# A change to a kernel

A Trainium2 kernel in raw Bass. Each change is traced through the code before it is run; then its result is given, and at the end why.

## The inputs

From the reference program:

~~~python
D_MODEL = 1024
BATCH = 1
SEQ = 256
DEPTH = 2
GRID_W = 64
CTX_LEN = 256
ROPE_BASE = 10000.0
EPS = 1e-6
N_MOD = 6
N_EVEN = (DEPTH + 1) // 2
N_ODD = DEPTH // 2
ATTN_BLK = 128
CONV_W = 4
CONV_PAD = (2, 1)
MLA_HEADS = 8
MLA_NOPE = 64
MLA_ROPE = 32
MLA_QK = MLA_NOPE + MLA_ROPE
MLA_V = 64
MLA_Q_RANK = 384
MLA_KV_RANK = 256
LRU_WIDTH = 512
LRU_BLOCKS = 8
LRU_BLOCK_DIM = LRU_WIDTH // LRU_BLOCKS
LRU_C = 8.0
AB_IN = MLA_Q_RANK + MLA_KV_RANK + MLA_ROPE + 2 * LRU_WIDTH
AB_OUT = MLA_HEADS * MLA_V + LRU_WIDTH
SWA_HEADS = 8
SWA_KV_HEADS = 2
SWA_HD = 64
WINDOW = 128
SSD_HEADS = 8
SSD_HD = 64
SSD_INNER = SSD_HEADS * SSD_HD
SSD_STATE = 128
SSD_GROUPS = 2
SSD_CHUNK = 128
SSD_CONV_DIM = SSD_INNER + 2 * SSD_GROUPS * SSD_STATE
CD_IN = SWA_HEADS * SWA_HD + 2 * SWA_KV_HEADS * SWA_HD + SSD_INNER + SSD_CONV_DIM + 2 * SSD_HEADS
CD_OUT = SWA_HEADS * SWA_HD + SSD_INNER
N_EXPERTS = 32
N_GROUPS = 4
EXPERTS_PER_GROUP = N_EXPERTS // N_GROUPS
TOP_K = 2
~~~

The reference program's inputs, by name, type and shape:

~~~text
x: float32 [1, 256, 1024]
c: float32 [1, 1024]
ctx: float32 [1, 256, 1024]
c_ctx: float32 [1024]
ada_w: float32 [2, 1024, 6144]
ada_b: float32 [2, 6144]
norm1_g: float32 [2, 1024]
norm2_g: float32 [2, 1024]
ab_w_in: float32 [1, 1024, 1696]
ab_w_out: float32 [1, 1024, 1024]
mla_q_norm_g: float32 [1, 384]
mla_w_q_up: float32 [1, 384, 768]
mla_kv_norm_g: float32 [1, 256]
mla_w_kv_up: float32 [1, 256, 1024]
mla_q_head_g: float32 [1, 96]
mla_k_head_g: float32 [1, 96]
lru_conv_w: float32 [1, 4, 512]
lru_conv_b: float32 [1, 512]
lru_w_a: float32 [1, 2, 8, 64, 64]
lru_b_a: float32 [1, 2, 512]
lru_w_x: float32 [1, 2, 8, 64, 64]
lru_b_x: float32 [1, 2, 512]
lru_lambda: float32 [1, 2, 512]
cd_w_in: float32 [1, 1024, 2320]
cd_w_out: float32 [1, 1024, 1024]
swa_q_head_g: float32 [1, 64]
swa_k_head_g: float32 [1, 64]
swa_sink: float32 [1, 8]
ssd_conv_w: float32 [1, 4, 1024]
ssd_conv_b: float32 [1, 1024]
ssd_a_log: float32 [1, 2, 8]
ssd_dt_bias: float32 [1, 2, 8]
ssd_d: float32 [1, 2, 8]
ssd_norm_g: float32 [1, 512]
router_w: float32 [1024, 32]
router_b: float32 [32]
moe_w_gate: float32 [2, 32, 1024, 512]
moe_w_up: float32 [2, 32, 1024, 512]
moe_w_down: float32 [2, 32, 512, 1024]
~~~

## The kernel

This version passes the check below. Parts that the changes do not touch are left out, as marked.

~~~python
import numpy as np
from contextlib import ExitStack
import concourse.bass as bass
from concourse import mybir
F32 = mybir.dt.float32
I32 = mybir.dt.int32
U32 = mybir.dt.uint32
ALU = mybir.AluOpType
ACT = mybir.ActivationFunctionType
AX = mybir.AxisListType
P = 128
D = 1024
KC = D // P
SEQ = 256
NT = 4
LT = SEQ // P
T = NT * P
NMOD = 6
EPS = 1e-6
BANK = 512
QR, KVR, RP = 384, 256, 32
NH, NOPE, QK, VD = 8, 64, 96, 64
LRU = 512
TM = QR + KVR + RP
HD = 64
KVH = 2
ST = 128
NE, NG, EPG, TOPK, DE = 32, 4, 8, 2, 512
# ... lines 29 to 35 left out
        self.engine, self.sem, self.n = engine, sem, 0
    def step(self, ins):
        self.n += 1
        ins.then_inc(self.sem, 1)
        self.engine.wait_ge(self.sem, self.n)
    def go(self, ins):
        self.n += 1
        ins.then_inc(self.sem, 1)
    def wait(self):
        self.engine.wait_ge(self.sem, self.n)
def cut(region, offset, *dims):
    n = int(np.prod(dims))
    flat = region[:, offset:offset + n]
    if len(dims) == 1:
        return flat
    names = "abcd"[:len(dims)]
    spec = f"p ({' '.join(names)}) -> p {' '.join(names)}"
    return flat.rearrange(spec, **{k: v for k, v in zip(names[1:], dims[1:])})
class Core:
    def __init__(self, nc, ctx, ins, outs):
# ... lines 56 to 59 left out
        self.ring = [sb("ring0", 12288), sb("ring1", 12288)]
        self.x_flat = sb("x", NT * D)
        self.h_flat = sb("h", NT * D)
        self.ht_flat = sb("ht", NT * D)
        self.scr = sb("scratch", 15360)
        self.x = cut(self.x_flat, 0, NT, D)
        self.h = cut(self.h_flat, 0, NT, D)
        self.ht = cut(self.ht_flat, 0, KC, T)
        self.ident = sb("ident", P)
        self.cols_ab = sb("cols_ab", 49)
        self.cols_cd = sb("cols_cd", 44)
        self.stat = sb("stat", 184)
# ... lines 72 to 74 left out
        self.ps = [ctx.enter_context(nc.psum_tensor(f"bank{b}", [P, BANK], F32)) for b in range(8)]
        self.mod = nc.dram_tensor("mod", [2, 2 * NMOD * D], F32).ap()
        self.sorted_out = nc.dram_tensor("sorted_out", [(MAXB[0] + 1) * MB, D], F32).ap()
        self.act_chain = Chain(nc.scalar, self.sem("act_chain"))
        self.dve_chain = Chain(nc.vector, self.sem("dve_chain"))
# ... lines 80 to 92 left out
    def bank(self, b, *dims):
        return cut(self.ps[b], 0, *dims)
class Modulation:
    CH = NMOD * D // BANK
    Q = P // 32
# ... lines 98 to 101 left out
        self.ring = [cut(r, at, KC, BANK) for r, at in ring]
        self.scales = [a for a, (_, ch) in enumerate(self.chunks) if ch // 2 % 3 == 1]
        self.bias = tables[:, 0:self.n * P]
# ... lines 105 to 112 left out
        step, v = self.c.dve_chain.step, self.c.nc.vector
# ... lines 114 to 118 left out
        layer, ch = self.chunks[a]
# ... lines 120 to 142 left out
    def finish(self, a, bank, done):
        v = self.c.nc.vector
        part = self.bias[:, a * P:(a + 1) * P]
        last = v.tensor_tensor(part, self.c.ps[bank][:, 0:P], part, ALU.add)
        if a in self.scales:
            self.c.dve_chain.step(last)
            g = self.scales.index(a)
            last = v.scalar_tensor_tensor(part, part, 1.0, self.gain[:, g * P:(g + 1) * P], ALU.add, ALU.mult)
        last.then_inc(done, 1)
# ... lines 152 to 177 left out
    w_in = [c.sem(f"ada_w_in{a}") for a in range(md.n)]
    cond = cut(c.ht_flat, 0, 2, KC)
    product, row_done, stored = c.sem("ada_product"), c.sem("ada_row_done"), c.sem("mod_stored")
# ... lines 181 to 226 left out
    at = (layer * NMOD + slot) * D
    return c.mod[stream, at:at + n * D].partition_broadcast(P)
def norm_stage(c, layer, half, tiles, prefetch=None, at=0):
# ... lines 230 to 232 left out
    ss = c.stat[:, 0:NT]
    n = len(tiles)
    mod_in, sums, mean, root, h_ready, turned, ht_ready = (
        c.sem(x) for x in ("mod_in", "square_sums", "mean_ready", "root_ready", "h_ready", "h_turned", "ht_ready"))
# ... lines 237 to 277 left out
def load_chunk(c, sp, w_dram, w_in, chunk_of, ch):
    c0, n = chunk_of[ch]
    sp.dma_start(cut(c.ring[1], (ch % 3) * KC * BANK, KC, n),
                 w_dram.rearrange("o (p k) n -> p (o k) n", k=KC)[:, :, c0:c0 + n]).then_inc(w_in[ch % 3], 16)
def softplus_head(c, x, e):
    nc, step = c.nc, c.dve_chain.step
# ... lines 284 to 286 left out
    nc, step = c.nc, c.dve_chain.step
# ... lines 288 to 298 left out
def row_bcast(ap, n=P):
    return ap[0].partition_broadcast(n)
def conv_channels(c, dst, src, m, w_cols, b_col, width):
    nc, step = c.nc, c.dve_chain.step
# ... lines 303 to 311 left out
    nc, step = c.nc, c.dve_chain.step
# ... lines 313 to 320 left out
    nc, step = c.nc, c.dve_chain.step
    v = w.rearrange("p h (a two f) -> p h a two f", a=2, two=2)
    x1, x2 = v[:, :, :, 0, :], v[:, :, :, 1, :]
    cb = cos.unsqueeze(1).to_broadcast([P, heads, 2, f])
# ... lines 325 to 347 left out
        self.sp = [c.scr[:, 15272 + 8 * j:15280 + 8 * j] for j in range(3)]
# ... lines 349 to 356 left out
        self.work = [c.scr[:, 2688 + j * NH * QK:2688 + (j + 1) * NH * QK] for j in range(2)]
        self.sq = c.ring[1][:, 8704:8704 + NH * QK]
# ... lines 359 to 362 left out
def project_lru_stage(c, m, w_in):
    nc, i = c.nc, c.i
    S = c.sem
    cb = c.cols_ab
    NB = 4
    units = [(0, j, m.xrp[:, j, :, 2:2 + SEQ]) for j in range(4)]
# ... lines 369 to 372 left out
    product, out_a, out_v = S("proj_product"), S("proj_copied_act"), S("proj_copied_dve")
# ... lines 374 to 377 left out
        S(x) for x in ("log_a_ready", "tanh_ready", "a_ready", "root_in_ready", "root_ready", "lru_gate_gelu"))
    def copied(engine, u):
        if u in by_vector:
            engine.wait_ge(out_v, u - by_vector[0] + 1)
        else:
            engine.wait_ge(out_a, u + 1 if u < by_vector[0] else u + 1 - len(by_vector))
    def source(u):
        dst = units[u][2]
        src = c.ps[u % NB][:, 0:int(np.prod(dst.shape[1:]))]
# ... lines 387 to 407 left out
            def project(u):
                ch, idx, _ = units[u]
                if idx == 0:
                    pe.wait_ge(w_in[ch % 3], 16 * (ch // 3 + 1))
                if u >= NB:
                    copied(pe, u - NB)
                w = cut(c.ring[1], (ch % 3) * KC * BANK, KC, CHUNKS_AB[ch][1])
                for k in range(KC):
                    if ch % 2:
                        lhs, rhs = c.ht[:, k, idx * P:(idx + 1) * P], w[:, k, :]
                    else:
                        lhs, rhs = w[:, k, idx * P:(idx + 1) * P], c.ht[:, k, :]
                    last = nc.tensor.matmul(c.ps[u % NB][:, 0:rhs.shape[1]], lhs, rhs, start=k == 0, stop=k == KC - 1)
                last.then_inc(product, 1)
# ... lines 422 to 439 left out
            def copy_out(u):
                act.wait_ge(product, u + 1)
                nc.scalar.activation(units[u][2], source(u), ACT.Copy).then_inc(out_a, 1)
# ... lines 443 to 470 left out
            def copy_out(u):
                dve.wait_ge(product, u + 1)
                v.tensor_copy(units[u][2], source(u)).then_inc(out_v, 1)
            def decay(d):
                a, gi, _, _, _ = m.lru[d]
                dve.wait_ge(gated, 8 * (d + 1))
                for j in range(4):
                    v.tensor_scalar(a[:, j, :], a[:, j, :], m.lam[:, 4 * d + j:4 * d + j + 1], None, ALU.mult).then_inc(log_a, 1)
                step(v.tensor_tensor(gi[:, :, :], gi[:, :, :], m.xc[:, :, :], ALU.mult))
# ... lines 480 to 529 left out
def mla_stage(c, m, md):
    nc, i = c.nc, c.i
    S = c.sem
    lat_sum, lat_mean, lat_root, lat_norm, lat_turned, cq_t, ckv_t = (
        S(x) for x in ("latent_sums", "latent_mean", "latent_root", "latent_normed", "latent_turned", "cq_turned_copied", "ckv_turned_copied"))
    up, up_out, mean_r, root_r, head_ready, head_turned, head_copied = (
        S(x) for x in ("up_product", "up_copied", "head_mean", "head_root", "head_ready", "head_turned", "head_t_copied"))
# ... lines 537 to 541 left out
    ss = c.stat[:, 8:16]
# ... lines 543 to 550 left out
    with nc.Block() as block:
# ... lines 552 to 583 left out
            def project(n):
                t = n % NT
                if n >= 2:
                    pe.wait_ge(up_out, n - 1)
                for q, b in enumerate(up_banks(n)):
                    if n < NT:
                        for k in range(QR // P):
                            last = nc.tensor.matmul(c.ps[b][:, 0:4 * QK], m.cqt[:, k, t * P:(t + 1) * P],
                                                    m.wq[:, k, q * 4 * QK:(q + 1) * 4 * QK], start=k == 0, stop=k == QR // P - 1)
                    else:
                        for k in range(KVR // P):
                            last = nc.tensor.matmul(c.ps[b][:], m.ckvt[:, k, t * P:(t + 1) * P],
                                                    m.wkv[:, k, q * BANK:(q + 1) * BANK], start=k == 0, stop=k == KVR // P - 1)
                last.then_inc(up, 1)
# ... lines 598 to 615 left out
        def _(act):
            for t in range(NT):
                c.act_chain.step(nc.scalar.activation(m.junk, m.tm[:, t, 0:QR], ACT.Square, accum_out=lat[:, t:t + 1]))
                c.act_chain.step(nc.scalar.activation(m.junk[:, 0:KVR], m.tm[:, t, QR:QR + KVR], ACT.Square,
                                                      accum_out=lat[:, NT + t:NT + t + 1]))
# ... lines 621 to 626 left out
            def copy_up(n):
# ... lines 628 to 631 left out
                for q, b in enumerate(up_banks(n)):
                    if n < NT:
                        last = nc.scalar.activation(m.work[n % 2][:, q * 4 * QK:(q + 1) * 4 * QK], c.ps[b][:, 0:4 * QK], ACT.Copy)
                    else:
                        src = c.bank(b, 4, NOPE + VD)
# ... lines 637 to 641 left out
            def root(n):
# ... lines 643 to 691 left out
def attention_stage(c, units, qt, kt, v_of, scale, dst_t, p, pt, width, sink=None, mask=None, sp_work=None, md=None):
    nc = c.nc
    n = len(units)
    scored, masked, nmax_r, exp_r, p_ready, turned, pt_ready, product, out_r = (
# ... lines 696 to 706 left out
    with nc.Block() as block:
# ... lines 708 to 770 left out
        def _(act):
            def exponential(u):
# ... lines 773 to 777 left out
                nc.scalar.activation(p[:, s, k0 * P:T], c.ps[s][:, k0 * P:T], ACT.Exp, bias=nm[s], scale=scale,
                                     accum_out=rs[s]).then_inc(exp_r, 1)
# ... lines 780 to 792 left out
        def _(dve):
# ... lines 794 to 813 left out
            def copy_out(u):
                h, t, _ = units[u]
                dve.wait_ge(product, u + 1)
                r = slice((h % 2) * 64, (h % 2) * 64 + 64)
                nc.vector.tensor_copy(dst_t[r, h // 2, t * P:(t + 1) * P], c.ps[5 + u % 2][r, 0:P]).then_inc(out_r, 1)
# ... lines 819 to 841 left out
def output_stage(c, layer, tiles, wo, halves, free, sp_work=None, pool_work=None):
    nc = c.nc
    gate_in, product, taken = c.sem("out_gate_in"), c.sem("out_product"), c.sem("out_added")
# ... lines 845 to 847 left out
    units = [(t, q) for t in tiles for q in range(2)]
    with nc.Block() as block:
# ... lines 850 to 860 left out
        def _(pe):
            for u, (t, q) in enumerate(units):
                if u >= 4:
                    pe.wait_ge(taken, u - 3)
                for k in range(KC):
                    src = halves[k // 4][:, k % 4, t * P:(t + 1) * P]
# ... lines 867 to 869 left out
        def _(dve):
            dve.wait_ge(gate_in, 16 * len(streams))
            for u, (t, q) in enumerate(units):
                dve.wait_ge(product, u + 1)
                cols = slice(q * BANK, (q + 1) * BANK)
# ... lines 875 to 892 left out
        self.before = cut(c.scr, 320, 2, P)
# ... lines 894 to 916 left out
        self.eps = c.scr[:, 1948:1949]
        self.part = c.scr[:, 2448:2448 + T]
        self.pairs = cut(c.scr, 2448, 2, nt, NE)
# ... lines 920 to 931 left out
def front_stage(c, m, tiles):
    nc, nt = c.nc, m.nt
    S = c.sem
    cols_in, rows_in, eps_set, means, roots, scaled, turned, ht_ready, h_ready = (
        S(x) for x in ("mod_columns_in", "mod_rows_in", "eps_set", "square_means", "roots_ready", "roots_spread", "x_turned", "ht_ready", "h_ready"))
    part_logits, part_copied, logits, scored, chosen, ranked, stacked = (
        S(x) for x in ("part_logits", "part_copied", "router_logits", "router_scores", "experts_chosen", "ranks", "ident_stacked"))
    compared, load_ranks, placed, sums_ready = (S(x) for x in ("loads_compared", "load_ranks", "experts_placed", "places_summed"))
    streams = range(nt // LT)
    ss = c.stat[:, 0:NT]
# ... lines 942 to 944 left out
    with nc.Block() as block:
        @block.sync
        def _(sp):
            at = (m.layer * NMOD + 3) * D
# ... lines 949 to 958 left out
        def _(act):
# ... lines 960 to 968 left out
            for s in streams:
                for b in range(4):
                    act.wait_ge(turned, 4 * s + b + 1)
                    for k in (2 * b, 2 * b + 1):
                        last = nc.scalar.activation(c.ht[:, k, s * W:(s + 1) * W], c.bank(4 + b, 2, W)[:, k % 2, :], ACT.Identity,
                                                    bias=m.modcol[:, s, 0, k:k + 1], scale=m.modcol[:, s, 1, k:k + 1])
# ... lines 975 to 979 left out
            nc.scalar.activation(m.sc[:, 0:nt, :], c.bank(1, 16, NE)[:, 0:nt, :], ACT.Sigmoid).then_inc(scored, 1)
        @block.tensor
        def _(pe):
# ... lines 983 to 1018 left out
            nc.tensor.matmul(c.bank(6, 3, NE), m.before[0:NE, 1, :], m.sums[0:NE, :, :], start=True, stop=True).then_inc(sums_ready, 1)
        @block.vector
        def _(dve):
            step, go, wait, v = c.dve_chain.step, c.dve_chain.go, c.dve_chain.wait, nc.vector
            v.memset(m.eps, EPS).then_inc(eps_set, 1)
            v.tensor_reduce(m.stack, c.ident[:].rearrange("p (q e) -> p e q", e=MB), AX.X, ALU.add).then_inc(stacked, 1)
            for s in streams:
# ... lines 1026 to 1028 left out
                for t in range(s * LT, (s + 1) * LT):
                    v.tensor_scalar(m.diag[:, t, :], c.ident[:], ss[:, t:t + 1], None, ALU.mult).then_inc(scaled, 1)
# ... lines 1031 to 1040 left out
            wait()
# ... lines 1042 to 1045 left out
            wait()
# ... lines 1047 to 1054 left out
            wait()
# ... lines 1056 to 1058 left out
            wait()
            for t in range(nt):
                go(v.max_index(m.which[:, t, :], m.best[:, t, :], m.gs[:, t, :]))
            wait()
# ... lines 1063 to 1070 left out
            wait()
            for t in range(nt):
                go(v.max_index(m.which[:, t, :], m.best[:, t, :], m.bi[:, t, :]))
            wait()
# ... lines 1075 to 1099 left out
            wait()
# ... lines 1101 to 1109 left out
            wait()
# ... lines 1111 to 1115 left out
def load_matrix(c, m, sp, e, j, name):
    at = slice(e, e + 1) if isinstance(e, int) else bass.ds(e, 1)
    if name == "moe_w_down":
        dst, src, done = m.down[j], c.i[name].rearrange("l e (p k) n -> l p e (k n)", k=DE // P), m.down_in[j]
    else:
        dst, src, done = m.gu[j][:, int(name == "moe_w_up")], c.i[name].rearrange("l e (p k) n -> l p e (k n)", k=KC), m.gu_in[j]
    sp.dma_start(dst.rearrange("p k n -> p (k n)"), src[m.layer][:, at, :].rearrange("p e n -> p (e n)")).then_inc(done, 16)
# ... lines 1123 to 1128 left out
def load_router(c, m, sp):
    sp.dma_start(m.rw, c.i["router_w"].rearrange("(p k) e -> p k e", k=KC)).then_inc(m.small_in, 16)
    sp.dma_start(m.rb, c.i["router_b"].partition_broadcast(P)).then_inc(m.small_in, 16)
    sp.dma_start(m.count, c.i["count"]).then_inc(m.small_in, 16)
    sp.dma_start(m.before, c.i["before"].rearrange("p (a b) -> p a b", a=2)).then_inc(m.small_in, 16)
def experts_stage(c, m):
    nc, nt = c.nc, m.nt
    S = c.sem
    gathered, xt_ready, gu_product, silu_r, hm_ready, hmt_ready, y_product, y_copied = (
        S(x) for x in ("rows_gathered", "rows_turned", "gate_up_product", "silu_ready", "hidden_ready", "hidden_turned",
                       "down_product", "block_out_copied"))
# ... lines 1140 to 1146 left out
    def bound(engine, e, low, high):
        at = slice(e, e + 1) if isinstance(e, int) else bass.ds(e, 1)
# ... lines 1149 to 1151 left out
    with nc.Block() as block:
        @block.sync
        def _(sp):
            def refill(place, j):
# ... lines 1156 to 1158 left out
                sp.sem_inc(released, 1)
                load_gate_up(c, m, sp, e, j)
                sp.wait_ge(y_product, end)
                sp.sem_inc(released, 1)
# ... lines 1163 to 1205 left out
        def _(act):
            act.sem_inc(y_copied, 1)
# ... lines 1208 to 1210 left out
            def block_out(b, j, stored, times):
                act.wait_ge(gu_product, b + 1)
                nc.scalar.activation(m.sg, c.ps[1][:, 0:FQ], ACT.Silu).then_inc(silu_r, 1)
# ... lines 1214 to 1220 left out
            for j in range(YB):
                act.sem_inc(y_stored[j], 16)
            with act.Fori(0, quads) as r:
                for j in range(YB):
                    block_out(r * YB + j, j, y_stored[j], r * 16 + 16)
                act.sem_inc(rest_stored, 16 * YB)
            act.sem_inc(rest_stored, 16)
# ... lines 1228 to 1233 left out
            act.sem_inc(all_stored, 1)
        @block.vector
        def _(dve):
            v = nc.vector
            def pick(n):
                v.tensor_tensor(m.hit, m.count.unsqueeze(1).unsqueeze(1).to_broadcast([P, 2, nt, MB]),
                                m.cur.unsqueeze(3).to_broadcast([P, 2, nt, MB]), ALU.is_equal).then_inc(hits, 1)
# ... lines 1241 to 1244 left out
            def turn_rows():
                v.transpose(m.xt, c.bank(0, MB, KC).rearrange("p j k -> p k j")).then_inc(xt_ready, 1)
# ... lines 1247 to 1258 left out
def combine_stage(c, m, layer, tiles, out=None):
# ... lines 1260 to 1263 left out
    with nc.Block() as block:
# ... lines 1265 to 1281 left out
        def _(dve):
            step = c.dve_chain.step
# ... lines 1284 to 1286 left out
                y0, y1 = m.pair[:, t, 0, :], m.pair[:, t, 1, :]
                step(nc.vector.tensor_scalar(y0, y0, c.wsel[:, t:t + 1], None, ALU.mult))
                step(nc.vector.scalar_tensor_tensor(y0, y1, c.wsel[:, NT + t:NT + t + 1], y0, ALU.mult, ALU.add))
                step(nc.vector.tensor_tensor(y0, y0, m.gate[:, t // LT, :], ALU.mult))
                nc.vector.tensor_tensor(c.x[:, t, :], c.x[:, t, :], y0, ALU.add).then_inc(added, 1)
def moe(c, m, tiles, out=None):
# ... lines 1293 to 1299 stand in the diff
class MixerCD:
# ... lines 1301 to 1314 stand in the diff
        self.rope = cut(c.scr, o + 128, 2, LT, 2, HD // 4)
        self.sink = c.scr[:, o + 256:o + 264]
        self.alog, self.bias = c.scr[:, o + 272:o + 288], c.scr[:, o + 288:o + 304]
        self.d2 = cut(c.scr, o + 304, 2, SH)
        self.d2_flat = c.scr[:, o + 304:o + 304 + 2 * SH]
        self.ng = c.scr[:, o + 320:o + 320 + SI]
        o += 320 + SI
        self.a, self.kb = cut(c.scr, o, NT, 2 * SH), cut(c.scr, o + 64, NT, 2 * SH)
        self.sp = [cut(c.scr, o + 128 + 64 * j, NT, 2 * SH) for j in range(3)]
        self.far = cut(c.scr, o + 320, LT, P)
        self.u = cut(c.h_flat, 0, 8, T)
# ... lines 1326 to 1399 stand in the diff
                last.then_inc(product, 1)
            def cumulate():
                acc = c.bank(0, 32, SH)
                for s in range(NT):
                    base = s // LT * LT
# ... lines 1405 to 1411 left out
            def turn_inputs(s):
                if s >= 2:
                    pe.wait_ge(xs_copied, s - 1)
                for j in range(4):
                    last = nc.tensor.transpose(c.bank(6 + s % 2, 4, P)[:, j, :], m.u[:, j, s * P:(s + 1) * P], c.ident[:])
                last.then_inc(xs_turned, 1)
            def products(g):
                b = 3 - 2 * g
                for s in range(NT):
                    last = nc.tensor.matmul(c.bank(b + s // 2, 2, SEQ)[:, s % 2, :], m.u[:, 4 + g, s * P:(s + 1) * P],
# ... lines 1422 to 1521 stand in the diff
            dve.sem_inc(dt_e, 1)
            dve.wait_ge(dt_exp, 1)
            softplus_tail(c, m.dt[:, :, :], *m.sp)
            dve.wait_ge(a_exp, 1)
# ... lines 1526 to 1531 stand in the diff
                conv_channels(c, m.u, m.xbp, j, [c.cols_cd[:, 8 * w + j:8 * w + j + 1] for w in range(4)], c.cols_cd[:, 32 + j:33 + j], 4)
                dve.sem_inc(conv_r, 1)
            dve.wait_ge(cum_r, 1)
# ... lines 1535 to 1586 stand in the diff
    mean_r, root_r, ready, turned, copied = (S(x) for x in ("head_mean", "head_root", "head_ready", "head_turned", "head_t_copied"))
    units = [(m.q[:, t, :], m.qg, t, NH, m.qt, t) for t in range(LT)]
    units += [(m.kv[:, t, 0:KVH * HD], m.kg, t if t < LT else None, KVH, m.kt, t) for t in range(NT)]
    first = [sum(u[3] for u in units[:n]) for n in range(len(units) + 1)]
    ss = c.stat[:, 16:16 + first[-1]]
    def heads_of(n):
        w, heads = units[n][0], units[n][3]
        return w.rearrange("p (h f) -> p h f", h=heads), ss[:, first[n]:first[n + 1]]
    with nc.Block() as block:
# ... lines 1596 to 1599 left out
        def _(pe):
            for n, (w, _, _, heads, _, _) in enumerate(units):
                pe.wait_ge(ready, n + 1)
                if n >= 2:
                    pe.wait_ge(copied, n - 1)
# ... lines 1605 to 1609 left out
        def _(act):
            act.wait_ge(mean_r, 1)
            nc.scalar.activation(ss, ss, ACT.Sqrt).then_inc(root_r, 1)
            for n, (_, _, _, heads, dst, t) in enumerate(units):
# ... lines 1614 to 1618 left out
                act.sem_inc(copied, 1)
        @block.vector
        def _(dve):
            step, v = c.dve_chain.step, nc.vector
            for n in range(len(units)):
                w3, s = heads_of(n)
                sq = m.work[:, n % 2, 0:units[n][3] * HD].rearrange("p (h f) -> p h f", h=units[n][3])
                step(v.tensor_tensor(sq, w3, w3, ALU.mult))
                step(v.tensor_reduce(s, sq, AX.X, ALU.add))
            v.tensor_scalar(ss, ss, 1.0 / HD, EPS, ALU.mult, ALU.add).then_inc(mean_r, 1)
            dve.wait_ge(root_r, 1)
            step(v.reciprocal(ss, ss))
            for n, (_, g, t, heads, _, _) in enumerate(units):
# ... lines 1632 to 1637 left out
                dve.sem_inc(ready, 1)
def program(nc, ins, outs):
    with ExitStack() as ctx:
# ... lines 1641 to 1644 left out
        last = Modulation(c, [(1, 6, Modulation.CH)], [(c.ring[0], j * KC * BANK) for j in range(3)],
                          c.ring[1][:, 8192:9216], c.ring[1][:, 9216:10240])
# ... lines 1647 to 1650 left out
        w_in = [c.sem(f"ab_w_in{j}") for j in range(3)]
# ... lines 1652 to 1658 left out
        def loads(sp):
            sp.dma_start(m.wo, ins["ab_w_out"].rearrange("o (k p) n -> p (o k) n", p=P)).then_inc(wo_in, 16)
# ... lines 1661 to 1669 left out
        units = [(h, t, 0 if t < LT else LT) for t in everyone for h in range(NH)]
        attention_stage(c, units, m.qt, lambda h: m.kt[:, h, :], lambda h, k: m.v[:, k, h * VD:(h + 1) * VD],
                        QK ** -0.5, m.attn_t, m.p, m.pt, QK, sp_work=loads, md=last)
        output_stage(c, 0, everyone, m.wo, (m.attn_t, m.gr), 11168, lambda sp: load_expert(c, mo, sp, 0, 0), clear_spare_blocks)
        moe(c, mo, everyone)
        c.clear_semaphores()
        mo = MoE(c, 1)
        m = MixerCD(c)
# ... lines 1678 to 1684 stand in the diff
        def loads(sp):
            sp.dma_start(m.wo, ins["cd_w_out"].rearrange("o (k p) n -> p (o k) n", p=P)).then_inc(wo_in, 16)
            load_expert(c, mo, sp, 0, 0)
            sp.wait_ge(wo_in, 16)
        swa_heads_stage(c, m, loads)
        units = [(h, t, 0) for t in range(LT) for h in range(NH)]
        attention_stage(c, units, m.qt, lambda h: m.kt[:, h // (NH // KVH), :],
                        lambda h, k: m.kv[:, k, KVH * HD + h // (NH // KVH) * HD:KVH * HD + (h // (NH // KVH) + 1) * HD],
                        HD ** -0.5, m.attn_t, m.p, m.pt, HD, sink=m.sink, mask=lambda t: (1 - t, m.far[:, t, :]))
# ... lines 1694 to 1700 left out
def shape_constants():
# ... lines 1702 to 1712 left out
    tri = np.stack([np.hstack([upto, one]), np.hstack([none, upto]),
# ... lines 1714 to 1721 left out
def kernel(**inputs):
# ... lines 1723 to 1727 left out
    ins = {k[3:]: nc.dram_tensor(k, v.shape, mybir.dt.from_np(v.dtype), kind="ExternalInput").ap() for k, v in arrays.items()}
# ... lines 1729 to 1731 left out
~~~

## The check

Each version is built for the chip and then run in the instruction-level simulator with its race detector on. The run must end, and the outputs must be finite and agree with the reference within bounds. A version can fail by a data race, a semaphore race, a deadlock, NaN or inf, wrong values, a read of memory that it has not written, or a refusal by the build. The simulator fills memory that was never written with NaN and refuses most reads of bytes that still belong to an earlier tile.

## Change 1, to the kernel above

~~~diff
--- before.py
+++ after.py
@@ -1293,7 +1293,7 @@
     front_stage(c, m, tiles)
     experts_stage(c, m)
     combine_stage(c, m, m.layer, tiles, out)
-CHUNKS_CD = [(2304, 16), (1280, 512), (1792, 512), (0, 512), (512, 256), (768, 512)]
+CHUNKS_CD = [((512, 256), (2304, 16)), ((1280, 512),), ((1792, 512),), ((768, 512),), ((0, 512),)]
 SH = 8
 SI = SH * HD
 SWA = NH * HD
@@ -1301,14 +1301,16 @@
     def __init__(self, c):
         self.q = cut(c.scr, 0, LT, SWA)
         self.kv = cut(c.scr, 1024, NT, 2 * KVH * HD)
-        self.z = cut(c.scr, 2048, LT, SI)
+        self.z = cut(c.scr, 2048, 4, SEQ)
         self.dt = cut(c.scr, 3072, NT, 2 * SH)
         self.xbp = cut(c.scr, 3200, 8, 2, SEQ + 4)
         self.qt = cut(c.scr, 7360, NH, SEQ)
         self.kt = cut(c.scr, 9408, KVH, T)
         self.y_t = cut(c.scr, 10432, 4, SEQ)
         self.tri = cut(c.scr, 11456, 4, 2 * P)
-        self.y = cut(c.scr, 12480, LT, SI)
+        self.y, self.sq = (cut(c.ring[1], at, 4, SEQ) for at in (9216, 10240))
+        self.root = c.ring[1][:, 11264:11264 + SEQ]
+        self.ones, self.eps, self.d_col = c.scr[:, 14912:15040], c.scr[:, 15040:15041], c.scr[:, 15041:15045]
         o = 13504
         self.qg, self.kg = c.scr[:, o:o + HD], c.scr[:, o + HD:o + 2 * HD]
         self.rope_flat = c.scr[:, o + 128:o + 256]
@@ -1326,74 +1328,89 @@
         self.xs = cut(c.ring[0], 0, NT, SI)
         self.xdt = cut(c.ring[0], 2048, 2, NT, SI)
         self.cb = cut(c.ring[0], 6144, 2, 2, NT, SEQ)
-        self.e = [cut(r, at, NT, SEQ) for r, at in ((c.ring[0], 10240), (c.ring[0], 11264), (c.scr, 12480))]
+        places = ((c.ring[0], 10240), (c.ring[0], 11264), (c.scr, 12480), (c.ring[1], 8192), (c.scr, 3200), (c.scr, 4224))
+        self.e = [cut(r, at, NT, SEQ) for r, at in places]
+        self.diagonal = [cut(r, at, 2, SEQ + P)[:, :, 0:P] for r, at in places]
         self.wo = cut(c.ring[1], 0, KC, D)
         self.p = cut(c.ring[1], 9472, 3, T)
         self.pt = cut(c.ring[1], 11008, 2, 4, P)
         self.attn_t = cut(c.ht_flat, 0, 4, SEQ)
         self.work = cut(c.ht_flat, 1024, 2, SI)
+def load_cd_chunk(c, sp, w_in, ch):
+    n = sum(cols for _, cols in CHUNKS_CD[ch])
+    w = cut(c.ring[1], (ch % 3) * KC * BANK, KC, n)
+    src, at = c.i["cd_w_in"].rearrange("o (p k) n -> p (o k) n", k=KC), 0
+    for c0, cols in CHUNKS_CD[ch]:
+        sp.dma_start(w[:, :, at:at + cols], src[:, :, c0:c0 + cols]).then_inc(w_in[ch % 3], 16)
+        at += cols
 def project_ssd_stage(c, m, w_in):
     nc, i = c.nc, c.i
     S = c.sem
-    units = [(0, t, m.dt[:, t, :]) for t in range(NT)]
-    units += [(1 + j // 4, j % 4, m.xbp[:, j, :, 2:2 + SEQ]) for j in range(8)]
-    units += [(3, t, m.q[:, t, :]) for t in range(LT)]
-    units += [(4, t, m.kv[:, t, :]) for t in range(NT)]
-    units += [(5, t, m.z[:, t, :]) for t in range(LT)]
-    FIRST = 12
+    ROWS, XBC, GATE, QUERY = 0, 4, 12, 16
+    units = [(0, t) for t in range(NT)] + [(1 + j // 4, j) for j in range(8)] + [(3, j) for j in range(4)] + [(4, t) for t in range(LT)]
+    weights_in = [32, 16, 16, 48, 32]
     steps_in, side = S("ssd_steps_in"), S("cd_small_in")
     product, out_v, out_a, pads = S("proj_product"), S("proj_copied_dve"), S("proj_copied_act"), S("pads_zeroed")
     conv_r, u_ready, dt_e, dt_exp, a_exp, a_ready = S("conv_ready"), S("u_ready"), S("dt_ready"), S("dt_exp"), S("a_exp"), S("a_ready")
     xs_turned, xs_copied, cum_r, gram, gram_out, row_r, e_in, e_exp, m_ready, y_part, y_done = (
         S(x) for x in ("xs_turned", "xs_copied", "cumulated", "cb_product", "cb_masked", "row_broadcast", "exponent_ready", "decay_ready",
-                       "mixer_ready", "head_done", "y_done"))
-    y_mean, y_root, y_normed, y_turned, yt_copied, y_sq = (
-        S(x) for x in ("y_mean", "y_root", "y_normed", "y_turned", "y_t_copied", "y_squares"))
-    ss = c.stat[:, 8:10]
-    ctx_tiles, lat_tiles = range(LT, NT), range(LT)
+                       "mixer_ready", "pair_done", "y_done"))
+    y_mean, y_root, y_sq, consts = S("y_mean"), S("y_root"), S("y_squares"), S("ones_set")
+    lat_tiles = range(LT)
     NS = 2 * SH
-    def used(d, t):
-        return [s for s in lat_tiles if (s <= t if d == 0 else s >= t)] + list(ctx_tiles)
+    SMALL = 16 * 7
+    def head_of(n):
+        return n // 4 * 2 + n % 2, n // 2 % 2
+    def column(n):
+        h, d = head_of(n)
+        return d * SH + h
+    def reach(d, s):
+        if s >= LT:
+            return slice(0, SEQ)
+        return slice(s * P, SEQ) if d == 0 else slice(0, (s + 1) * P)
     def bank_of(u):
-        return 1 + u % 4 if u < FIRST else (5, 3, 4)[(u - FIRST) % 3]
+        if u < GATE:
+            return 1 + u % 4
+        return (5, 3, 4, 5)[u - GATE] if u < QUERY else (5, 0)[u - QUERY]
     def copied(engine, u):
-        if u < NT:
-            engine.wait_ge(out_v, u + 1)
+        if u < XBC:
+            engine.wait_ge(out_v, 2 * u + 2)
         else:
-            engine.wait_ge(out_a, u - NT + 1)
+            engine.wait_ge(out_a, u - XBC + 1)
     with nc.Block() as block:
         @block.sync
         def _(sp):
             sp.dma_start(m.bias, i["ssd_dt_bias"].rearrange("o d h -> o (d h)")[0].partition_broadcast(P)).then_inc(steps_in, 16)
             sp.dma_start(m.alog, i["ssd_a_log"].rearrange("o d h -> o (d h)")[0].partition_broadcast(P)).then_inc(steps_in, 16)
             loads = [(m.tri, i["tri"].rearrange("p (a b) -> p a b", a=4)), (m.far, i["far"].rearrange("p (a b) -> p a b", a=2)),
-                     (m.d2_flat, i["ssd_d"].rearrange("o d h -> o (d h)")[0].partition_broadcast(P)), (m.ng, row_bcast(i["ssd_norm_g"])),
+                     (m.d2_flat, i["ssd_d"].rearrange("o d h -> o (d h)")[0].partition_broadcast(P)),
                      (m.qg, row_bcast(i["swa_q_head_g"])), (m.kg, row_bcast(i["swa_k_head_g"])), (m.rope_flat, i["rope_cd"]),
                      (m.sink, row_bcast(i["swa_sink"]))]
             for dst, src in loads:
                 sp.dma_start(dst, src).then_inc(side, 16)
-            for ch in range(3, len(CHUNKS_CD)):
-                sp.wait_ge(product, sum(u[0] <= ch - 3 for u in units))
-                load_chunk(c, sp, i["cd_w_in"], w_in, CHUNKS_CD, ch)
-            sp.wait_ge(side, 16 * len(loads))
+            sp.wait_ge(product, XBC)
+            load_cd_chunk(c, sp, w_in, 3)
+            sp.wait_ge(product, XBC + 4)
+            load_cd_chunk(c, sp, w_in, 4)
+            sp.wait_ge(side, SMALL)
         @block.gpsimd
         def _(pool):
             zero_pads(c, m.xbp, 8)
             pool.sem_inc(pads, 1)
+            nc.gpsimd.memset(m.ones, 1.0).then_inc(consts, 1)
+            nc.gpsimd.memset(m.eps, EPS).then_inc(consts, 1)
         @block.tensor
         def _(pe):
             def project(u):
-                ch, idx, _ = units[u]
-                if idx == 0:
-                    pe.wait_ge(w_in[ch % 3], 16 * (ch // 3 + 1))
-                if 4 <= u < FIRST:
-                    copied(pe, u - 4)
-                if u >= FIRST + 3:
-                    copied(pe, u - 3)
-                w = cut(c.ring[1], (ch % 3) * KC * BANK, KC, CHUNKS_CD[ch][1])
+                ch, idx = units[u]
+                if u == 0 or units[u - 1][0] != ch:
+                    pe.wait_ge(w_in[ch % 3], weights_in[ch])
+                w = cut(c.ring[1], (ch % 3) * KC * BANK, KC, sum(cols for _, cols in CHUNKS_CD[ch]))
                 for k in range(KC):
                     if ch in (1, 2):
-                        lhs, rhs = w[:, k, idx * P:(idx + 1) * P], c.ht[:, k, :]
+                        lhs, rhs = w[:, k, idx % 4 * P:(idx % 4 + 1) * P], c.ht[:, k, :]
+                    elif ch == 3:
+                        lhs, rhs = w[:, k, idx * P:(idx + 1) * P], c.ht[:, k, 0:SEQ]
                     else:
                         lhs, rhs = c.ht[:, k, idx * P:(idx + 1) * P], w[:, k, :]
                     last = nc.tensor.matmul(c.ps[bank_of(u)][:, 0:rhs.shape[1]], lhs, rhs, start=k == 0, stop=k == KC - 1)
@@ -1422,100 +1439,117 @@
                                             m.u[:, 6 + g, 0:SEQ], start=True, stop=True)
                 last.then_inc(gram, 1)
             def row(n):
-                hd = n % 2 * SH + n // 2
-                if n >= 2:
-                    pe.wait_ge(e_in, NT * (n - 1))
+                if n >= 4:
+                    pe.wait_ge(e_exp, n - 3)
                 for j in range(LT):
-                    last = nc.tensor.matmul(c.ps[1 + n % 2][:, 0:SEQ], m.a[:, j, hd:hd + 1].to_broadcast([P, P]), m.tri[:, 2 * (n % 2) + j, :],
-                                            start=j == 0, stop=j == LT - 1)
+                    last = nc.tensor.matmul(c.ps[1 + n % 4][:, 0:SEQ], m.a[:, j, column(n):column(n) + 1].to_broadcast([P, P]),
+                                            m.tri[:, 2 * head_of(n)[1] + j, :], start=j == 0, stop=j == LT - 1)
                 last.then_inc(row_r, 1)
+            def pair_product(w):
+                j, d = w // 2, w % 2
+                pe.wait_ge(m_ready, 2 * w + 2)
+                out = c.bank(6 + j // 2, 2, SEQ)[:, j % 2, :]
+                order = range(NT) if d == 0 else (1, 0, 2, 3)
+                for s in order:
+                    for half in range(2):
+                        r, h = slice(half * HD, (half + 1) * HD), 2 * j + half
+                        last = nc.tensor.matmul(out[r, reach(d, s)], m.xdt[:, d, s, h * HD:(h + 1) * HD],
+                                                m.e[(2 * w + half) % 6][:, s, reach(d, s)],
+                                                start=d == 0 and s == order[0], stop=d == 1 and s == order[-1])
+                last.then_inc(y_part, 1)
             for u in range(10):
+                if u >= 4:
+                    copied(pe, u - 4)
                 project(u)
             pe.wait_ge(a_ready, 1)
-            pe.wait_ge(side, 16 * 8)
+            pe.wait_ge(side, SMALL)
             cumulate()
             pe.wait_ge(u_ready, 4)
             turn_inputs(0)
             turn_inputs(1)
-            project(10)
+            for u in (10, 11):
+                copied(pe, u - 4)
+                project(u)
             turn_inputs(2)
             turn_inputs(3)
-            project(11)
-            project(12)
+            project(GATE)
+            copied(pe, 10)
+            project(GATE + 1)
+            copied(pe, 11)
+            project(GATE + 2)
+            copied(pe, GATE)
+            project(GATE + 3)
             pe.wait_ge(u_ready, 8)
-            copied(pe, 11)
+            products(1)
+            copied(pe, GATE + 2)
             products(0)
-            products(1)
+            pe.wait_ge(xs_copied, NT)
             pe.wait_ge(gram_out, 2)
-            project(13)
-            pe.wait_ge(xs_copied, NT)
-            row(0)
-            row(1)
-            for n in range(NS):
-                h, d = n // 2, n % 2
-                if n + 2 < NS:
-                    row(n + 2)
-                pe.wait_ge(m_ready, n + 1)
-                for t in lat_tiles:
-                    for s in used(d, t):
-                        last = nc.tensor.matmul(c.ps[6 + t][:, h * HD:(h + 1) * HD], m.e[n % 3][:, s, t * P:(t + 1) * P],
-                                                m.xdt[:, d, s, h * HD:(h + 1) * HD], start=d == 0 and s == used(0, t)[0],
-                                                stop=d == 1 and s == NT - 1)
-                last.then_inc(y_part, 1)
-                if n % 2 == 0 and 14 + n // 2 < len(units):
-                    project(14 + n // 2)
-            pe.wait_ge(y_normed, LT)
-            for t in lat_tiles:
-                for j in range(4):
-                    last = nc.tensor.transpose(c.bank(1 + t, 4, P)[:, j, :], m.y[:, t, j * P:(j + 1) * P], c.ident[:])
-                last.then_inc(y_turned, 1)
+            for n in range(4):
+                row(n)
+            copied(pe, GATE + 3)
+            project(QUERY)
+            for w in range(NS // 2):
+                for n in (2 * w + 4, 2 * w + 5):
+                    if n < NS:
+                        row(n)
+                if w == 2:
+                    project(QUERY + 1)
+                pair_product(w)
+            pe.wait_ge(consts, 2)
+            for j in range(4):
+                pe.wait_ge(y_sq, j + 1)
+                last = nc.tensor.matmul(c.ps[5][:, 0:SEQ], m.ones, m.sq[:, j, :], start=j == 0, stop=j == 3)
+            last.then_inc(y_mean, 1)
         @block.scalar
         def _(act):
-            def copy_out(u, function=ACT.Copy):
-                act.wait_ge(product, u + 1)
-                dst = units[u][2]
-                src = c.ps[bank_of(u)][:, 0:int(np.prod(dst.shape[1:]))]
-                if len(dst.shape) == 3:
-                    src = src.rearrange("p (a b) -> p a b", b=dst.shape[2])
-                nc.scalar.activation(dst, src, function).then_inc(out_a, 1)
             def copy_input(s):
                 act.wait_ge(xs_turned, s + 1)
                 nc.scalar.activation(m.xs[:, s, :], c.ps[6 + s % 2][:], ACT.Copy).then_inc(xs_copied, 1)
+            def decay(n):
+                h, d = head_of(n)
+                e, row = m.e[n % 6], c.ps[1 + n % 4][:, 0:SEQ]
+                off = slice(P, SEQ) if d == 0 else slice(0, P)
+                act.wait_ge(e_in, 2 * n + 2)
+                nc.scalar.activation(e[:, d, off], row[:, off], ACT.Exp, bias=m.kb[:, d, column(n):column(n) + 1])
+                for s in range(LT, NT):
+                    nc.scalar.activation(e[:, s, :], row, ACT.Exp, bias=m.kb[:, s, column(n):column(n) + 1])
+                nc.scalar.activation(m.diagonal[n % 6], m.diagonal[n % 6], ACT.Exp).then_inc(e_exp, 1)
             act.wait_ge(steps_in, 32)
             nc.scalar.activation(m.alog, m.alog, ACT.Exp).then_inc(a_exp, 1)
             act.wait_ge(dt_e, 1)
             nc.scalar.activation(m.sp[0], m.sp[0], ACT.Exp).then_inc(dt_exp, 1)
             for j in range(8):
-                copy_out(4 + j)
+                act.wait_ge(product, XBC + j + 1)
+                nc.scalar.activation(m.xbp[:, j, :, 2:2 + SEQ], c.bank(bank_of(XBC + j), 2, SEQ), ACT.Copy).then_inc(out_a, 1)
                 act.wait_ge(conv_r, j + 1)
                 nc.scalar.activation(m.u[:, j, :], m.u[:, j, :], ACT.Silu).then_inc(u_ready, 1)
                 if j in (5, 6):
                     copy_input(2 * (j - 5))
                     copy_input(2 * (j - 5) + 1)
-            copy_out(12)
-            copy_out(13)
+            for j in range(4):
+                act.wait_ge(product, GATE + j + 1)
+                nc.scalar.activation(m.z[:, j, :], c.ps[bank_of(GATE + j)][:, 0:SEQ], ACT.Silu).then_inc(out_a, 1)
             for n in range(NS):
-                act.wait_ge(e_in, NT * (n + 1))
-                nc.scalar.activation(m.e[n % 3], m.e[n % 3], ACT.Exp).then_inc(e_exp, 1)
-                if n % 2 == 0 and 4 <= n < 4 + 2 * NT:
-                    copy_out(12 + n // 2)
-            for t in lat_tiles:
-                copy_out(len(units) - LT + t, ACT.Silu)
-            for t in lat_tiles:
-                act.wait_ge(y_done, t + 1)
-                nc.scalar.activation(m.work[:, t, :], m.y[:, t, :], ACT.Square, accum_out=ss[:, t:t + 1]).then_inc(y_sq, 1)
+                decay(n)
+                if n in (3, 9):
+                    t = n // 6
+                    act.wait_ge(product, QUERY + t + 1)
+                    nc.scalar.activation(m.q[:, t, :], c.ps[bank_of(QUERY + t)][:], ACT.Copy).then_inc(out_a, 1)
+            for j in range(4):
+                act.wait_ge(y_done, j + 1)
+                nc.scalar.activation(m.sq[:, j, :], m.y[:, j, :], ACT.Square).then_inc(y_sq, 1)
             act.wait_ge(y_mean, 1)
-            nc.scalar.activation(ss, ss, ACT.Sqrt).then_inc(y_root, 1)
-            for t in lat_tiles:
-                act.wait_ge(y_turned, t + 1)
-                nc.scalar.activation(m.y_t[:, :, t * P:(t + 1) * P], c.bank(1 + t, 4, P), ACT.Copy).then_inc(yt_copied, 1)
+            nc.scalar.activation(m.root, c.ps[5][:, 0:SEQ], ACT.Sqrt, bias=m.eps, scale=1.0 / SI).then_inc(y_root, 1)
         @block.vector
         def _(dve):
-            step, v = c.dve_chain.step, nc.vector
+            step, go, v = c.dve_chain.step, c.dve_chain.go, nc.vector
+            KV = 2 * KVH * HD
             for u in range(NT):
                 dve.wait_ge(product, u + 1)
-                v.tensor_copy(units[u][2], c.ps[bank_of(u)][:, 0:2 * SH]).then_inc(out_v, 1)
-            dve.wait_ge(out_v, NT)
+                v.tensor_copy(m.dt[:, u, :], c.ps[bank_of(u)][:, KV:KV + 2 * SH]).then_inc(out_v, 1)
+                v.tensor_copy(m.kv[:, u, :], c.ps[bank_of(u)][:, 0:KV]).then_inc(out_v, 1)
+            dve.wait_ge(out_v, 2 * NT)
             dve.wait_ge(steps_in, 32)
             step(v.tensor_tensor(m.dt[:, :, :], m.dt[:, :, :], m.bias.unsqueeze(1).to_broadcast([P, NT, 2 * SH]), ALU.add))
             softplus_head(c, m.dt[:, :, :], m.sp[0])
@@ -1526,6 +1560,11 @@
             step(v.tensor_scalar(m.alog, m.alog, -1.0, None, ALU.mult))
             step(v.tensor_tensor(m.a[:, :, :], m.dt[:, :, :], m.alog.unsqueeze(1).to_broadcast([P, NT, 2 * SH]), ALU.mult))
             dve.sem_inc(a_ready, 1)
+            dve.wait_ge(side, SMALL)
+            step(v.tensor_tensor(m.d2[:, 0, :], m.d2[:, 0, :], m.d2[:, 1, :], ALU.add))
+            pairs = m.d2[:, 0, :].rearrange("p (j half) -> p half j", half=2)
+            go(v.tensor_copy(m.d_col[0:HD, :], pairs[0:HD, 0, :]))
+            go(v.tensor_copy(m.d_col[HD:P, :], pairs[HD:P, 1, :]))
             dve.wait_ge(pads, 1)
             for j in range(8):
                 dve.wait_ge(out_a, j + 1)
@@ -1535,52 +1574,51 @@
             acc = c.ps[0][:, 0:NT * 2 * SH].rearrange("p (t h) -> p t h", t=NT)
             step(v.tensor_scalar(m.kb[:, 0:LT, :], acc[:, 0:LT, :], -1.0, None, ALU.mult))
             step(v.tensor_tensor(m.kb[:, LT:, :], acc[:, LT:, :], m.a[:, LT:, :], ALU.subtract))
-            dve.wait_ge(side, 16 * 8)
-            for g in range(2):
-                dve.wait_ge(gram, g + 1)
-                b = 3 - 2 * g
-                for d in range(2):
-                    step(v.tensor_tensor(m.cb[:, d, g, 0:LT, :], c.bank(b, 2, SEQ), m.tri[:, 2 * d:2 * d + 2, :], ALU.mult))
-                    step(v.tensor_copy(m.cb[:, d, g, LT:, :], c.bank(b + 1, 2, SEQ)))
-                dve.sem_inc(gram_out, 1)
             dve.wait_ge(xs_copied, NT)
             for d in range(2):
                 for s in range(NT):
-                    c.dve_chain.go(v.tensor_tensor(m.xdt[:, d, s, :].rearrange("p (h f) -> p h f", h=SH), m.xs[:, s, :].rearrange("p (h f) -> p h f", h=SH),
-                                         m.dt[:, s, d * SH:(d + 1) * SH].unsqueeze(2).to_broadcast([P, SH, HD]), ALU.mult))
+                    go(v.tensor_tensor(m.xdt[:, d, s, :].rearrange("p (h f) -> p h f", h=SH), m.xs[:, s, :].rearrange("p (h f) -> p h f", h=SH),
+                                       m.dt[:, s, d * SH:(d + 1) * SH].unsqueeze(2).to_broadcast([P, SH, HD]), ALU.mult))
+            for i_g, g in enumerate((1, 0)):
+                dve.wait_ge(gram, i_g + 1)
+                b = 3 - 2 * g
+                for d in range(2):
+                    go(v.tensor_tensor(m.cb[:, d, g, 0:LT, :], c.bank(b, 2, SEQ), m.tri[:, 2 * d:2 * d + 2, :], ALU.mult))
+                    go(v.tensor_copy(m.cb[:, d, g, LT:, :], c.bank(b + 1, 2, SEQ)))
+                c.dve_chain.wait()
+                dve.sem_inc(gram_out, 1)
+            def exponent(n):
+                dve.wait_ge(row_r, n + 1)
+                if n >= 6:
+                    dve.wait_ge(y_part, (n - 6) // 2 + 1)
+                for s in lat_tiles:
+                    at = slice(s * P, (s + 1) * P)
+                    v.tensor_scalar(m.e[n % 6][:, s, at], c.ps[1 + n % 4][:, at], m.kb[:, s, column(n):column(n) + 1], 0.0, ALU.add, ALU.min
+                                    ).then_inc(e_in, 1)
+            def finish(j):
+                dve.wait_ge(y_part, 2 * j + 2)
+                step(v.scalar_tensor_tensor(m.y[:, j, :], m.u[:, j, 0:SEQ], m.d_col[:, j:j + 1], c.bank(6 + j // 2, 2, SEQ)[:, j % 2, :],
+                                            ALU.mult, ALU.add))
+                dve.wait_ge(out_a, 8 + j + 1)
+                v.tensor_tensor(m.y[:, j, :], m.y[:, j, :], m.z[:, j, :], ALU.mult).then_inc(y_done, 1)
+            for n in range(4):
+                exponent(n)
+            for w in range(NS // 2):
+                for n in (2 * w, 2 * w + 1):
+                    h, d = head_of(n)
+                    dve.wait_ge(e_exp, n + 1)
+                    v.tensor_tensor(m.e[n % 6], m.e[n % 6], m.cb[:, d, h // (SH // 2)], ALU.mult).then_inc(m_ready, 1)
+                for n in (2 * w + 4, 2 * w + 5):
+                    if n < NS:
+                        exponent(n)
+                if w % 2 == 0 and w > 0:
+                    finish(w // 2 - 1)
+            finish(3)
+            dve.wait_ge(y_root, 1)
+            step(v.reciprocal(m.root, m.root))
+            for j in range(4):
+                go(v.scalar_tensor_tensor(m.y_t[:, j, :], m.y[:, j, :], c.cols_cd[:, 40 + j:41 + j], m.root, ALU.mult, ALU.mult))
             c.dve_chain.wait()
-            def exponent(n):
-                hd = n % 2 * SH + n // 2
-                dve.wait_ge(row_r, n + 1)
-                if n >= 3:
-                    dve.wait_ge(y_part, n - 2)
-                for s in range(NT):
-                    v.tensor_scalar(m.e[n % 3][:, s, :], c.ps[1 + n % 2][:, 0:SEQ], m.kb[:, s, hd:hd + 1], 0.0, ALU.add, ALU.min
-                                    ).then_inc(e_in, 1)
-            exponent(0)
-            exponent(1)
-            for n in range(NS):
-                h, d = n // 2, n % 2
-                dve.wait_ge(e_exp, n + 1)
-                v.tensor_tensor(m.e[n % 3], m.e[n % 3], m.cb[:, d, h // (SH // 2)], ALU.mult).then_inc(m_ready, 1)
-                if n + 2 < NS:
-                    exponent(n + 2)
-            step(v.tensor_tensor(m.d2[:, 0, :], m.d2[:, 0, :], m.d2[:, 1, :], ALU.add))
-            dve.wait_ge(y_part, NS)
-            dve.wait_ge(out_a, len(units) - NT)
-            for t in lat_tiles:
-                w = m.work[:, t, :]
-                step(v.tensor_tensor(w.rearrange("p (h f) -> p h f", h=SH), m.xs[:, t, :].rearrange("p (h f) -> p h f", h=SH),
-                                     m.d2[:, 0, :].unsqueeze(2).to_broadcast([P, SH, HD]), ALU.mult))
-                step(v.tensor_tensor(m.y[:, t, :], c.ps[6 + t][:], w, ALU.add))
-                step(v.tensor_tensor(m.y[:, t, :], m.y[:, t, :], m.z[:, t, :], ALU.mult))
-                dve.sem_inc(y_done, 1)
-            dve.wait_ge(y_sq, LT)
-            v.tensor_scalar(ss, ss, 1.0 / SI, EPS, ALU.mult, ALU.add).then_inc(y_mean, 1)
-            dve.wait_ge(y_root, 1)
-            step(v.reciprocal(ss, ss))
-            for t in lat_tiles:
-                v.scalar_tensor_tensor(m.y[:, t, :], m.y[:, t, :], ss[:, t:t + 1], m.ng, ALU.mult, ALU.mult).then_inc(y_normed, 1)
 def swa_heads_stage(c, m, sp_work):
     nc = c.nc
     S = c.sem
@@ -1678,7 +1716,7 @@
         w_in = [c.sem(f"cd_w_in{j}") for j in range(3)]
         def first_chunks(sp):
             for ch in range(3):
-                load_chunk(c, sp, ins["cd_w_in"], w_in, CHUNKS_CD, ch)
+                load_cd_chunk(c, sp, w_in, ch)
         norm_stage(c, 1, 0, everyone, first_chunks)
         project_ssd_stage(c, m, w_in)
         wo_in = c.sem("cd_wo_in")
~~~

### Trace

1. The diff, in order.
 - `CHUNKS_CD`: five chunks, chunk 0 made of two column ranges.
 - `MixerCD`: `z` transposed, `y`/`sq`/`root` moved to ring1 at 9216/10240/11264, `ones`/`eps`/`d_col` placed in scratch, six `e` slots, `diagonal` views.
 - `load_cd_chunk`: one DMA per range on `w_in[ch % 3]`.
 - Units, `bank_of`, `copied`, `reach`, `head_of`: new numbering and banks.
 - Sync and gpsimd: seven small loads, `consts`.
 - PE: `row` over banks 1 to 4, `pair_product` into banks 6 and 7, new sequence, ones-matmul into bank 5.
 - ACT: `decay`, SiLU gates, query copies, squares, root.
 - DVE: two copies per unit, `d_col`, `exponent`, `finish`, final scaling.
 - `first_chunks`: calls the new loader.

2. Weights. Does each wait see its full count? `w_in[0]` gets 32 from chunk 0 and 16 from chunk 3, so 48. `w_in[1]` gets 16 then 32, and `w_in[2]` gets 16. `weights_in = [32, 16, 16, 48, 32]` matches. Chunk 3 is loaded after product 4 and chunk 4 after product 8, when the old users of those regions are done. Columns 512 (kv) with 2304 (dt), 1280/1792, 768 (z) and 0 (q) give the copied offsets `KV = 256`. Closed.

3. Space. `o` starts at 13504 and still adds 320 + 512, so `a` is at 14336, `kb` at 14400, `sp` at 14464 to 14656, and `far` ends at 14912. `ones` is 14912:15040, `eps` 15040, `d_col` 15041:15045, inside 15360. The `e` slot at scratch 12480 ends at 13504. Slots 4 and 5 (3200:4224, 4224:5248) lie in `xbp`. `exponent` comes after all conv work on DVE, and conv has consumed every ACT write. Slot 3 (ring1 8192:9216) holds chunk 2, last read by project(11), and `exponent(3)` waits for row(3), later on PE. `y` begins at 9216. No overlap.

4. `diagonal`: two rows 384 apart, 128 wide. Offset 0 is e[0, 0:128], and offset 384 is e[1, 128:256]. These are the blocks that `exponent` writes. `decay` fills e[0, 128:256] for d=0 or e[1, 0:128] for d=1, plus the context rows. The remaining block, e[1, 0:128] for d=0, is not refilled, yet the `m.cb` multiply reads it. Could it carry NaN? For n=3 (d=1) it is e[0, 128:256] at ring1 8320:8448, which holds weights. For n=4 (d=0) it is scratch 3456:3584, which holds conv input. Ring0 held expert weights in layer 0. The slot at 12480 depends on layer-0 writes in left-out lines. `reach` skips the block in the matmuls, so finite stale data does no harm.

5. Early banks. Units 0 to 11 use banks 1 to 4. GATE uses 5, 3, 4, 5 and waits for copies 10, 11 and GATE. `products(1)` writes banks 1 and 2 after `u_ready` 8, so units 8 and 9 were copied. `products(0)` writes 3 and 4 after `copied(pe, GATE + 2)`. Rows wait for `gram_out` 2. Query 0 takes bank 5 after GATE+3 is copied, and query 1 takes bank 0 after `kb` was read. Ordered.

6. Deadlock? `xs_copied` 2 follows j=5, which needs product 10, and project(9) supplies it before the turns. The j=6 copies need turns 2 and 3, which follow projects 10 and 11, and these wait only for `out_a` 3 and 4. In the main loop, row(4) waits `e_exp` 1. decay(3) precedes the first query copy, whose product came before the loop. After decay(9) ACT needs product 18, issued at w=2 after row(9), which needs `e_exp` 6. `exponent(6)` needs `y_part` 1 and `exponent(15)` needs `y_part` 5. No cycle.

7. Rows and slots. row(n) waits `e_exp >= n-3`, so decay(n-4) has finished with the bank. `decay` waits `e_in >= 2n+2`, so DVE's reads of that row bank precede ACT's. Slot n%6 is reused after the matching pair product. Closed by those waits.

8. Accumulation. For j=0, w=0 starts at s=0 over all 256 columns on each half's quadrants, and w=1 continues with order 1, 0, 2, 3. j=1 starts only at w=2. Its start flag clears bits across bank 6 on those quadrants, but the Trainium skill (PSUM) says bits are cleared and not data, so finished j=0 sums survive. Values hold.

9. Who reads banks 6 and 7, and when? `finish(0)` reads `c.bank(6 + j // 2, 2, SEQ)[:, j % 2, :]`, bank 6 columns 0:256, after `y_part >= 2`. DVE reaches it at w=2. First come the multiplies for n=4 and 5, raising `m_ready` to 6, then exponent(8), exponent(9), then `finish(0)`. PE at w=2 issues row(8), row(9), the query product, then `pair_product(2)`. That has j=1, so it writes bank 6 columns 256:512, and its only new wait is `m_ready >= 6`.

10. Is there an edge from the bank read to those writes? `m_ready` 6 is raised before `finish(0)` in DVE order, so it cannot cover it. `y_done`, raised by `finish`, is waited on by ACT only. In the other direction `finish(0)` waits `y_part` 2, already given by w=1, not 3. So the DVE read and the PE writes to the same bank, on the same partitions, are unordered. The Trainium skill (PSUM) says that TensorE writing while VectorE reads one bank and quadrant collides even at disjoint columns, and that guarding must go by bank.

11. Does this repeat? At w=4 `finish(1)` reads bank 6 while PE writes bank 7, which is harmless. At w=6 `finish(2)` reads bank 7 columns 0:256, while `pair_product(6)`, j=3, writes bank 7 columns 256:512 after `m_ready` 14 alone. The same gap. `finish(3)` waits `y_part` 8, after all writes.

12. Tail. PE waits `consts` 2 and `y_sq` before using `ones` and `sq`. Bank 5 was drained at n=3. `eps` reaches ACT through `y_mean`. The gain in `cols_cd` 40:44 is loaded in left-out lines, within the 44-column tensor. `SMALL` = 112 matches seven loads, and `d_col` is covered by later chain waits.

13. Forecast: counts, slots and values hold up. The fault met first is the unordered bank 6 pair at w=2, repeated in bank 7 at w=6. It is missing on every schedule as an ordering edge, though actual overlap in time depends on timing. A report of a PSUM bank conflict is the expected failure.

Verdict before the run: it fails with a data race (chance of passing: 27 in 100).

### Result

The version failed with a data race.

~~~text
PsumBankConflict: PSUM bank conflict (core 0): DVE READ(bank6) and the earlier PE WRITE(bank6) both use PSUM bank 6, partitions 0-31, and nothing orders them: the earlier instruction is PE instruction #4883 and engine DVE is only synchronized with PE instructions through #4874.
Prior Instruction I-5201 :  PE Matmult wait:S[mixer_ready_185]>=6 out=[dt.float32@bank6_set+256:[[512, 64], [1, 256]]] in=[dt.float32@sb_scratch_set+3200:[[15360, 128], [1, 256]], dt.float32@sb_ring0_set+2176:[[12288, 128], [1, 64]]] start_tensor_calc=True stop_tensor_calc=False tile_size=(128, 64) tile_position=(0, 0) 
Current Instruction I-5664 : DVE TensorScalarPtr wait:S[pair_done_186]>=2 out=[dt.float32@sb_ring1_set+9216:[[12288, 128], [1, 256]]] in=[dt.float32@sb_h_set:[[4096, 128], [1, 256]], dt.float32@sb_scratch_set+15041:[[15360, 128], [1, 1]], dt.float32@bank6_set:[[512, 128], [1, 256]]] op0=AluOpType.mult reverse0=False op1=AluOpType.add reverse1=False apply_transpose=False is_tensor_scalar_addr=False is_scalar_tensor_tensor=True is_tensor_tensor_scan=False negate_second_output=False  update:S[dve_chain_2]++1
~~~

## Trying a fix

Steps 10 and 11 found it: PE #4883 is the first matmul of `pair_product(2)`, gated by `mixer_ready` 6, and the DVE read is `finish(0)`, synchronized only through row(9), #4874. The start of each odd `j` must wait for `y_done`, covering w=2 and w=6.

~~~diff
--- before.py
+++ after.py
@@ -1449,4 +1449,6 @@
                 j, d = w // 2, w % 2
                 pe.wait_ge(m_ready, 2 * w + 2)
+                if w % 4 == 2:
+                    pe.wait_ge(y_done, j)
                 out = c.bank(6 + j // 2, 2, SEQ)[:, j % 2, :]
                 order = range(NT) if d == 0 else (1, 0, 2, 3)
~~~

`y_done` 1 and 3 follow the bank reads of `finish(0)` and `finish(2)`, so both pairs become ordered. No cycle: `finish(0)` needs rows 8 and 9 and `y_part` 2; `finish(2)` needs `y_part` 6; PE supplies each before its new wait. The run already passed the multiplies of all six slots. The tail and the gain columns loaded in left-out lines remain the risk, a modest one. Chance of passing: 86 in 100.

The patched version passed the check.

The run confirms the order at w=2 and w=6; the patched version was not run on a chip. The patch cures both, giving up the overlap of `finish(0)` and `finish(2)`, gate multiply included, with the pair product that follows. "The start of each odd `j` must wait for `y_done`" is too strong: `finish` moved behind the bank's later writes, after the next multiplies, would be ordered too.

## Why change 1 failed

The deciding rule is in the message and in the Trainium skill's PSUM page: order is needed per bank and quadrant, not per address. In this stage of the before kernel, DVE read the head sums in banks 6 and 7 only after `dve.wait_ge(y_part, NS)`.

A chip would be harmed when the accesses overlap: the page measured TensorE writes against VectorE reads at disjoint columns raising `PSUM_COLLISION`, and colliding reads mostly returned wrong data.

The trace in hindsight. The forecast was right. Steps 9 and 10 decided it. The result is the report that step 13 expected. The second site, step 11, follows from the code but was not reported before the stop; in the patched version j=2 and j=3 still share bank 7, and the wait for `y_done` 3 orders them. Step 4 rested in part on left-out layer-0 lines, for the slot at 12480 and for what ring0 held; the patched version still uses those slots, so the simulator found no fault in them.

To carry over. When a change starts draining finished results while later matmuls still run, list the PSUM bank of each read and of each matmul allowed in flight by then, and require that semaphores, directly or through other engines, order each pair that shares a bank and quadrant, even at disjoint columns.
